# A change to a kernel

A Trainium2 kernel in raw Bass. Each change is traced through the code before it is run; then its result is given, and at the end why.

## The inputs

From the reference program:

~~~python
D_MODEL = 1024
BATCH = 1
SEQ = 512
DEPTH = 1
CHUNK = 64
N_META = 16
EPS = 1e-6
POOL_GROUPS = 4
POOL_WINDOWS = (2, 4, 8, 16)
POOL_WIDTH = D_MODEL // 4
POOL_GDIM = POOL_WIDTH // POOL_GROUPS
CONV_WIDTH = D_MODEL // 4
CONV_KSIZE = 31
FOX_HEADS = 8
FOX_HEAD_DIM = 64
FOX_WIDTH = FOX_HEADS * FOX_HEAD_DIM
Q_BLOCK = 128
N_BRANCH = 3
IN_SPLITS = (POOL_WIDTH, CONV_WIDTH, CONV_WIDTH, FOX_WIDTH, FOX_WIDTH, FOX_WIDTH, FOX_HEADS, N_BRANCH * D_MODEL)
N_IN = sum(IN_SPLITS)
N_GROUPS = 4
EXPERTS_PER_GROUP = 4
N_EXPERTS = N_GROUPS * EXPERTS_PER_GROUP
TOP_K = 2
EXPERT_HIDDEN = D_MODEL // 4
DEPTH_2 = 2
HEAD_DIM = 64
N_HEADS = D_MODEL // HEAD_DIM
A_KV_HEADS = 4
CMP_BLOCK = 32
CMP_STRIDE = 16
CMP_HIDDEN = 256
SEL_BLOCK = 64
N_SELECT = 16
WINDOW_A = 512
QUERY_BLOCK = 128
B_KV_HEADS = 2
WINDOW_B = 128
N_A_LAYERS = max(1, DEPTH_2 // 2)
D_FF = 2816
CONV_WIDTH_2 = 3
ROPE_THETA = 10000.0
NEG = -1e30
FORCE = 1e6
A_IN_COLS = sum(A_SPLIT)
def setup_inputs(seed=0):
    out = dict(first_inputs(seed))
    for name, value in second_inputs(seed + 1).items():
        if name != "x":
            out[name + "_2"] = value
    return out
def setup_inputs(seed=0):
    import zlib
    import numpy as np
    out = dict(_drawn_inputs(seed))
    spreads = {}
    factors = {'pool_b': 4.098,
     'conv_b': 4.715,
     'conv_ln_g': 3.561,
     'conv_ln_b': 4.772,
     'router_g_b': 3.297,
     'router_e_b': 8.0,
     'norm_attn_2': 7.506,
     'norm_ffn_2': 2.764,
     'kv_norm_2': 8.0,
     'b_sinks_2': 20.997,
     'ffn_conv_b_2': 2.81,
     'final_norm_2': 8.075}
    for name, (base, spread) in spreads.items():
        noise = np.random.default_rng([zlib.crc32(name.encode()), seed]).standard_normal(out[name].shape)
        drawn = base * np.exp(spread * noise) if base else spread * noise
        out[name] = jnp.asarray(drawn.astype(out[name].dtype))
    for name, factor in factors.items():
        out[name] = (out[name] * factor).astype(out[name].dtype)
    return out
~~~

## The kernel

This version passes the check below. Parts that the changes do not touch are left out, as marked.

~~~python
from contextlib import ExitStack
import numpy as np
import concourse.bass as bass
from concourse import mybir
F32 = mybir.dt.float32
F32R = mybir.dt.float32r
ALU = mybir.AluOpType
ACT = mybir.ActivationFunctionType
AX = mybir.AxisListType.X
P = 128
D = 1024
C = D // P
# ... lines 13 to 15 left out
QT = SEQ // P
HD = 64
EPS = 1e-6
NEG = -1e30
KC = 8
UNIT = KC * P
# ... lines 22 to 24 left out
N_EXP, EXP_HID = 16, 256
# ... lines 26 to 31 left out
SCALE = HD ** -0.5
# ... lines 33 to 43 left out
SLOTS = 4
AHEAD = 3
PICKS = 2
PAIRED = PICKS * SEQ
TILES = PAIRED // P
# ... lines 49 to 55 stand in the diff
        ("prio", 4), ("eps", 1), ("one", 1), ("slot", TILES), ("bound", TILES - 1), ("expert", N_EXP - 1), ("cell", CELLS),
        ("token", QT), ("cvalid", QT), ("cpos", 2 * CMP_B // 2)]
V0 = {}
N_VEC = 0
for _name, _count in VECS:
    V0[_name] = N_VEC
# ... lines 62 to 65 left out
C0 = {}
N_CONST = 0
for _name, _count in CONSTS:
# ... lines 69 to 75 stand in the diff
R = {}
N_RES = 0
for _name, _count in STAGES:
    R[_name] = N_RES
# ... lines 80 to 92 left out
ITEMS = {"fox": FOX_ITEMS, "nsa0": NSA_ITEMS, "nsa1": NSA_ITEMS, "swa": SWA_ITEMS}
# ... lines 94 to 102 left out
for _name, _items in ITEMS.items():
    A0[_name], Q0[_name], O0[_name], M0[_name] = _a, _q, _o, _m
    _n = len(_items) * CHUNKS[_name]
    _a, _q, _m = _a + _n, _q + CHUNKS[_name], _m + _n * MASKS[_name]
# ... lines 107 to 113 stand in the diff
for _name, _count in ALONE:
    L0[_name] = N_ALONE
    N_ALONE += _count
X0 = {"n1": 0, "n2": C, "na0": 2 * C, "nf0": 3 * C, "na1": 4 * C, "kv": 5 * C, "nf_1": 6 * C}
HID0 = {"pool": 0, "conv": 2, "merge": 4, "ffn0": 12, "ffn1": 12 + FC}
SQ0 = {"n1": 0, "ln": C, "n2": C + 2, "nf1": 2 * C + 2, "nf0": 3 * C + 2, "na1": 4 * C + 2, "nf_1": 5 * C + 2, "nfin": 6 * C + 2}
# ... lines 120 to 125 stand in the diff
    return M_UNITS if c == CELLS - 1 else 6 * c + 10
def hidden_result(c):
    return R["cells"] + (2 * c - 1 if c else 0)
# ... lines 129 to 132 left out
def build(nc, stream, experts, x_in, vecs_in, consts_in, invcnt_in, iota_in, out):
    with ExitStack() as ctx:
        def sb(name, shape, dt=F32):
            return ctx.enter_context(nc.sbuf_tensor(name, shape, dt))
        def sem(name):
            return ctx.enter_context(nc.semaphore(name))
        arena_at = (nc.sbuf_base + 31) // 32 * 32
        sb("arena", [P, 2 * FC * SEQ])
        HIDH = nc.alloc_sbuf_tensor_at("hid_hi", [P, FC * SEQ], F32R, offset=arena_at)
        HIDL = nc.alloc_sbuf_tensor_at("hid_lo", [P, FC * SEQ], F32R, offset=arena_at + FC * SEQ * 4)
        SPARE = nc.alloc_sbuf_tensor_at("spare", [P, C * T1], F32, offset=arena_at)
        raw_at = (nc.sbuf_base + 31) // 32 * 32
        raw = sb("raw", [P, SLOTS, UNIT])
        w_lo = nc.alloc_sbuf_tensor_at("w_lo", [P, SLOTS, UNIT], F32R, offset=raw_at)
        w_hi = sb("w_hi", [P, SLOTS, UNIT], F32R)
        x_at = (nc.sbuf_base + 31) // 32 * 32
        XH = sb("x_hi", [P, C, T1], F32R)
        XL = sb("x_lo", [P, C, T1], F32R)
        H = sb("resid", [P, C, T1])
        ev_at = (nc.sbuf_base + 31) // 32 * 32
        EV = sb("staged", [P, EV_SLOTS, 2 + T1])
        ts_at = (nc.sbuf_base + 31) // 32 * 32
# ... lines 155 to 157 left out
        vecs = sb("vecs", [P, N_VEC])
        consts = sb("consts", [P, N_CONST])
        gate48 = sb("gate48", [P, QT, 3 * NH])
        route = sb("route", [P, 12, QT, 16])
        ones2 = sb("ones_r", [P, P], F32R)
        gain_sq = sb("gain_squares", [P, C])
        one_root = sb("one_root", [P, 1])
# ... lines 165 to 170 stand in the diff
        low = FC * SEQ - C * T1
        cursor = [o_bytes]
        def over(name, shape, dt=F32, at=None):
# ... lines 174 to 192 left out
        glu = over("glu", [P, 2, KS - 1 + T1])
        sig = over("sig", [P, 2, T1])
        inv = over("inv_count", [P, 2, T1])
# ... lines 196 to 217 stand in the diff
            size = 4
            for s in shape[1:]:
                size *= s
            small[0] += -(-size // 32) * 32
            assert small[0] <= arena_at + 88 * KB
            return placed(name, small[0] - -(-size // 32) * 32, shape, dt)
# ... lines 224 to 226 left out
        SOFAR = brief("marks_before", [P, QT + 1, N_EXP])
        PLACE = brief("places", [P, QT, N_EXP])
        CHOSEN = brief("chosen_places", [P, QT, N_EXP])
        SLOT_OF = brief("slots_of_picks", [P, PICKS, QT])
        COUNT = brief("counts", [P, 3, N_EXP])
        CROSS = brief("crossings", [P, N_EXP - 1, TILES - 1])
# ... lines 233 to 239 stand in the diff
        q2_at = cursor[0]
        Q2 = over("q2", [P, 8, SEQ])
        ks_at = cursor[0]
        KSEL = over("k_sel", [P, 2, SEQ])
        KWIN = over("k_win", [P, 2, SEQ])
        VSEL = over("v_sel", [P, QT, 2 * P])
        VWIN = over("v_win", [P, QT, 2 * P])
# ... lines 247 to 265 left out
        PS = ctx.enter_context(nc.psum_tensor("psum", [P, 8, 512], F32))
# ... lines 267 to 278 left out
        lin_done = sem("lin_done")
        lin_free = sem("lin_free")
# ... lines 281 to 286 left out
        silu_done = sem("silu_done")
# ... lines 288 to 296 left out
        dve_ready = sem("dve_ready")
# ... lines 298 to 313 left out
        m_loaded = [sem(f"m_loaded{s}") for s in range(M_SLOTS)]
        iota_loaded = sem("iota_loaded")
        mw_hi = sem("mw_hi")
        m_ready = sem("m_ready")
# ... lines 318 to 331 stand in the diff
        y_hi = sem("y_hi")
        y_lo = sem("y_lo")
        def const(name, width=None, rows=P, start=0):
# ... lines 335 to 339 left out
        def moe_slot(kind, s):
            base, more = {"raw": (raw, raw_more), "hi": (w_hi, w_hi_more), "lo": (w_lo, w_lo_more)}[kind]
            return base[:, s, :] if s < SLOTS else more[:, s - SLOTS, :]
        def pair(r):
            return PS[:, 2 * (r % PAIRS):2 * (r % PAIRS) + 2, :]
# ... lines 345 to 363 left out
        def number(kind, i, n, per=1, count=A0):
# ... lines 365 to 371 left out
        def queries(kind, n):
            half, t = ITEMS[kind][n][0:2]
            q0 = P * t if kind != "fox" else META + P * (t - 1) if t else 0
            return QSTAGE[:, half, q0:q0 + P]
        def keys_of(kind, i, n):
            half, t = ITEMS[kind][n][0:2]
# ... lines 378 to 396 left out
        def values(kind, i, n, width, j):
            half = ITEMS[kind][n][0]
# ... lines 399 to 420 left out
        def out_place(kind, i, n):
            half, t = ITEMS[kind][n][0:2]
# ... lines 423 to 439 left out
        def _(sp):
            sp.dma_start(vecs[:, :], vecs_in).then_inc(vecs_loaded, 16)
            sp.dma_start(consts[:, 0:2 * P], consts_in[:, 0:2 * P]).then_inc(ones_loaded, 16)
            for i in range(4):
                sp.dma_start(H[:, 2 * i:2 * i + 2, :], x_in[:, 2 * i:2 * i + 2, :]).then_inc(x_loaded[i], 16)
            for s in range(SLOTS):
                sp.dma_start(raw[:, s, :], stream[s, :, :]).then_inc(raw_loaded[s], 16)
            sp.dma_start(inv[:, :, :], invcnt_in).then_inc(inv_loaded, 16)
            sp.dma_start(consts[:, 2 * P:], consts_in[:, 2 * P:]).then_inc(consts_loaded, 16)
            first = U["kc"] // SLOTS
            with sp.Fori(1, first) as i:
                for s in range(SLOTS):
                    sp.wait_ge(unit_used, i * SLOTS + (s + 1 - SLOTS))
                    sp.dma_start(raw[:, s, :], stream[i * SLOTS + s, :, :]).then_inc(raw_loaded[s], 16)
            for m in range(M_HID):
# ... lines 455 to 461 stand in the diff
                for u in range(6):
                    m = 6 * c - 2 + u
                    if m >= M_SLOTS:
                        sp.wait_ge(m_used, m + 1 - M_SLOTS)
                    sp.dma_start(moe_slot("raw", m % M_SLOTS), experts[bass.ds((now if u < M_HID else before) + u, 1), :, :].rearrange("o p n -> p (o n)"))\
                      .then_inc(m_loaded[m % M_SLOTS], 16)
            for m in range(M_UNITS - M_OUT, M_UNITS):
# ... lines 469 to 475 stand in the diff
                    sp.wait_ge(unit_used, i * SLOTS + (s + 1 - SLOTS))
                    sp.dma_start(raw[:, s, :], stream[i * SLOTS + s, :, :]).then_inc(raw_loaded[s], 16)
            for n in range(N_UNITS // SLOTS * SLOTS, N_UNITS):
                sp.wait_ge(unit_used, n + 1 - SLOTS)
                sp.dma_start(raw[:, n % SLOTS, :], stream[n, :, :]).then_inc(raw_loaded[n % SLOTS], 16)
            for c in range(0, C, 2):
                sp.wait_ge(h_ready, C + c + 2)
                sp.dma_start(out[:, c:c + 2, :], H[:, c:c + 2, META:T1]).then_inc(stored, 16)
            sp.wait_ge(stored, 16 * C // 2)
        @block.gpsimd
        def _(pool):
# ... lines 487 to 492 left out
            pool.memset(route[:, :, :, :], 0.0).then_inc(pads_zeroed, 1)
            pool.wait_ge(lin_done, L0["gath"] + C)
            for k in range(TILES):
                pool.memset(Y[:, k, :], 0.0).then_inc(y_zeroed, 1)
            pool.wait_ge(lin_done, L0["scat"] + C)
            pool.memset(EV[:, :, 0:2], 0.0).then_inc(pads_zeroed, 1)
        @block.tensor
        def _(pe):
            def take_pair(r):
                if not isinstance(r, int) or r >= PAIRS:
                    pe.wait_ge(lin_free, r - (PAIRS - 1))
            def three(outs_, slot, k, moving, start, stop):
                for p, (wt, part) in enumerate(((w_hi, 0), (w_hi, 1), (w_lo, 0))):
                    for o, m in zip(outs_, moving):
                        last = pe.matmul(o, wt[:, slot, k * P:(k + 1) * P], m[part], start=start and p == 0, stop=stop and p == 2,
                                         skip_group_check=True)
# ... lines 509 to 515 left out
            def unit(n, slot, r, rslot, t, src, ready=None, chunks=range(KC), first=True, last=True, ends=True):
# ... lines 517 to 520 left out
                for j, k in enumerate(chunks):
                    if ready is not None:
                        pe.wait_ge(ready[0], ready[1] + (j + 1) * (ready[2] if len(ready) > 2 else 1))
                    hi, lo = src(j)
                    mm = three(out_of(rslot, t), slot, k, moving_of(hi, lo, t), first and j == 0, last and j == len(chunks) - 1)
                mm.then_inc(unit_used if ends else lin_done, 1)
            def two_units(n, r, t, src, ready):
# ... lines 528 to 530 left out
                for k in range(KC):
                    pe.wait_ge(ready[0], ready[1] + k + 1)
                    hi, lo = src(k)
# ... lines 534 to 539 left out
            def turn(r, source, t):
                take_pair(r)
                tiles = token_tiles1() if t == T1 else [(P * i, 0, P * i, P) for i in range(QT)]
# ... lines 543 to 583 left out
            def attention(kind, results):
                body, depth, lag = len(ITEMS[kind]), DEPTH[kind], LAG[kind]
                nsa, fox = kind in ("nsa0", "nsa1"), kind == "fox"
                def step(i, n):
# ... lines 588 to 624 left out
                    if exists(kind, i, n - lag - 1) and not (meta and exists(kind, i, n - lag)):
# ... lines 626 to 638 left out
                        tiles = len(key_tiles(kind, m))
# ... lines 640 to 726 left out
            pe.wait_ge(dve_ready, 6)
            attention("fox", R["ot1"])
            turn_outputs(R["ot1"], 4, OT1[:, 1:QT + 1, :], T2)
            with pe.Fori(0, 4) as i:
                for m in range(2):
# ... lines 732 to 734 left out
                    pe.wait_ge(hid_ready, HID0["merge"])
                    pe.wait_ge(ev_used, E0["merge"])
# ... lines 737 to 741 left out
            unit(n, n % SLOTS, r, r % PAIRS, T2, x_of(T2), (x_ready, X0["n2"]))
            gathered_sum("n2", T2)
            pe.wait_ge(scaled, 2)
# ... lines 745 to 757 stand in the diff
            pe.matmul(pair(r)[:, 0, 0:QT * N_EXP], const("before"), MARK[:, :, :].rearrange("p t e -> p (t e)"), start=True, stop=False,
                      skip_group_check=True)
# ... lines 760 to 773 stand in the diff
                for i in range(QT):
                    for part, x in enumerate((XTH, XTL)):
                        for half in range(2):
# ... lines 777 to 782 stand in the diff
                    mm = pe.transpose(pair(hidden_result(c))[:, 1, j * P:(j + 1) * P], HE[:, c % 2, j * P:(j + 1) * P], ident)
                mm.then_inc(he_turned, 1)
# ... lines 785 to 808 stand in the diff
                            mm = pe.matmul(pair(r)[:, 0, :], x[:, part, f * P:(f + 1) * P], moe_slot(kind, s)[:, k * 512:(k + 1) * 512],
                                           start=f == 0 and p == 0, stop=f == C - 1 and p == 2, skip_group_check=True)
                    mm.then_inc(m_used, 1)
# ... lines 812 to 825 left out
            pe.wait_ge(tok_ready, TILES)
# ... lines 827 to 894 left out
            gathered_sum("nfin", T2)
        @block.scalar
# ... lines 897 to 903 stand in the diff
            def high_weights(n, i=None, per=0):
                if i is None and n >= N_UNITS:
# ... lines 906 to 911 left out
                act.activation(w_hi[:, slot, :], raw[:, slot, :], ACT.Copy).then_inc(hi_split, 1)
            def by_unit(n):
                act.wait_ge(unit_used, n + 1)
            def alone(l):
                act.wait_ge(lin_done, l + 1)
# ... lines 917 to 967 left out
            def attention(kind, following=None):
# ... lines 969 to 971 left out
                def step(i, n):
# ... lines 973 to 987 left out
                    if exists(kind, i, n - lag):
# ... lines 989 to 993 left out
                        tiles = key_tiles(kind, m)
                        if tiles[-1][2] is None:
                            cp = act.activation(turned_copy(m, P, None)[0:META, :], meta_turned(m), ACT.Copy)
                            tiles = tiles[:-1]
# ... lines 998 to 1049 left out
            def rope_results(name, n0, count, scale_from, between=None):
# ... lines 1051 to 1055 left out
                for n, (c, turned_) in enumerate(order):
# ... lines 1057 to 1061 left out
                    else:
                        by_unit(n0 + c)
                        stage((r0 + n) % PAIRS, e0 + n, (e0 + n) % EV_SLOTS, T2, back=1 if n else 0,
                              scale=SCALE if c >= scale_from else 1.0)
# ... lines 1066 to 1159 left out
            alone(L0["routerT"])
            r = R["routerT"]
            tiles = pair(r)[:, 0, :].rearrange("p (i n) -> p i n", i=QT)
# ... lines 1163 to 1196 stand in the diff
            cell_input(0)
            for c in range(CELLS):
                if c:
                    moe_high(6 * c + 1)
                    moe_high(6 * c + 2)
# ... lines 1202 to 1216 stand in the diff
            output_hi(TILES - 2)
            output_hi(TILES - 1)
            moe_ahead[0] = False
# ... lines 1220 to 1222 left out
            for c in range(C):
                act.wait_ge(lin_free, R["scat"] + c + 1)
# ... lines 1225 to 1228 left out
                act.activation(XH[:, c, META:T1], TS[:, c % 2, 0:T2], ACT.Copy).then_inc(hi_ready, 1)
            for c in range(4):
                r = R["kc"] + c if c < 2 else R["vc"] + c - 2
                if c == 2:
                    act.wait_ge(sq_used, S0["nf1"] + 2)
                    act.activation(TS[:, 2, 0:T2], pair(R["nf1"])[:, 0, :], ACT.Sqrt, bias=vec("eps"), scale=1.0 / D).then_inc(act_done, 1)
# ... lines 1235 to 1237 left out
                act.activation(EO[:, c, :, :], pair(r)[:, 0, :].rearrange("p (n a) -> p a n", a=2), ACT.Copy).then_inc(lin_free, 1)
# ... lines 1239 to 1244 left out
            def keep_tok2(c, ps):
                tiles = ps[:, 0, :].rearrange("p (i n) -> p i n", i=QT)
                if c == 0:
                    act.activation(gate48[:, :, :], tiles[:, :, 0:3 * NH], ACT.Sigmoid).then_inc(lin_free, 1)
                else:
                    v, half = (VSEL, VWIN)[(c - 1) // 2], (c - 1) % 2
# ... lines 1251 to 1281 left out
            def kv_high(c):
                for x in kv_chunks(c):
                    act.wait_ge(y_ready, X0["kv"] + x + 1)
                    act.activation(o_hi(x, T2), TS[:, x % 2, 0:T2], ACT.Copy).then_inc(hi_ready, 1)
# ... lines 1286 to 1298 left out
            act.activation(V3[:, :, :], pair(r + 3)[:, 0, :].rearrange("p (i n) -> p i n", i=QT), ACT.Copy).then_inc(lin_free, 2)
# ... lines 1300 to 1303 left out
            root("nfin", R["nfin"], T2, D)
        @block.vector
        def _(dve):
# ... lines 1307 to 1315 stand in the diff
                    return
                if i is None and n >= U["kc"] and moe_ahead[0]:
                    moe_low(n - U["kc"])
# ... lines 1319 to 1323 left out
            def then(ins):
                steps[0] = steps[0] + 1
                ins.then_inc(dve_step, 1)
                dve.wait_ge(dve_step, steps[0])
# ... lines 1328 to 1379 left out
            def attention(kind):
# ... lines 1381 to 1383 left out
                def step(i, n):
                    if exists(kind, i, n - late):
                        a = number(kind, i, n - late)
                        c, m = home(kind, i, n - late)
                        half, t = ITEMS[kind][m][0:2]
# ... lines 1389 to 1400 left out
                    if exists(kind, i, n):
                        a = number(kind, i, n)
                        half, t = ITEMS[kind][n][0:2]
# ... lines 1404 to 1406 left out
                        own = s[:, keys - width:keys]
# ... lines 1408 to 1427 left out
                    if kind != "fox" and exists(kind, i, n - 2):
# ... lines 1429 to 1434 left out
                        if nsa:
                            half, t, b = ITEMS[kind][m]
# ... lines 1437 to 1579 left out
            with dve.Fori(0, 4) as i:
                for m in range(2):
# ... lines 1582 to 1593 left out
                    hi = HIDH[:, bass.ds(i * (2 * T1) + (C + m) * T1, T2)]
                    lo = HIDL[:, bass.ds(i * (2 * T1) + (low - (C - m) * T1), T2)]
# ... lines 1596 to 1634 left out
            dve.tensor_tensor(less[:, :, 4:8], rest, wide(val[2]), ALU.subtract).then_inc(act_asked, 1)
            dve.wait_ge(act_done, DONE0["router"] + 1)
# ... lines 1637 to 1650 left out
                                   group.unsqueeze(3).to_broadcast([P, NTT, N_GRP, PER_GRP]), ALU.mult))
            def by_group(ap):
                return ap.rearrange("p t (g e) -> p t g e", g=N_GRP)
# ... lines 1654 to 1675 stand in the diff
            then(dve.tensor_copy(counts, pair(r)[:, 1, 0:N_EXP]))
            then(dve.tensor_tensor_scan(upto, consts[:, C0["ones"]:C0["ones"] + 1].to_broadcast([P, N_EXP]), counts, 0.0, ALU.mult, ALU.add))
# ... lines 1678 to 1683 stand in the diff
            for pick in range(PICKS):
                then(dve.tensor_tensor(CHOSEN[:, :, :], PLACE[:, :, :], PICK[:, pick, :, :], ALU.mult))
                then(dve.tensor_reduce(SLOT_OF[:, pick, :], CHOSEN[:, :, :], AX, ALU.add))
            dve.wait_ge(iota_loaded, 16)
            for i in range(QT):
# ... lines 1689 to 1694 stand in the diff
            then(dve.tensor_tensor(CROSS[:, :, :], under[:, 1:N_EXP].unsqueeze(2).to_broadcast([P, inner, TILES - 1]),
                                   row("bound", TILES - 1).unsqueeze(1).to_broadcast([P, inner, TILES - 1]), ALU.is_ge))
# ... lines 1697 to 1703 left out
            dve.tensor_copy(WALK[:, :, 0:CELLS], CELL[:, :, :]).then_inc(walk_ready, 1)
            own, after = (OWN[:, k, :, :] for k in range(2))
            slot = row("slot", TILES).unsqueeze(2).to_broadcast([P, TILES, N_EXP])
# ... lines 1707 to 1727 stand in the diff
            def hidden_lo(c):
# ... lines 1729 to 1738 stand in the diff
                if c == 0:
                    dve.wait_ge(y_zeroed, TILES)
# ... lines 1741 to 1746 left out
            def output_lo(k):
                dve.wait_ge(y_hi, k + 1)
                dve.tensor_tensor(YL[:, k, :], Y[:, k, :], YH[:, k, :].bitcast(F32), ALU.subtract).then_inc(y_lo, 1)
            def slot_tokens(k):
                dve.tensor_scalar(TOK[k // 4][:, k % 4, :], IOTA[:, 0:SEQ], TOKEN[:, k:k + 1], None, ALU.is_equal).then_inc(tok_ready, 1)
            for c in range(CELLS):
                if c:
                    moe_low(6 * c + 1)
# ... lines 1755 to 1767 stand in the diff
            freed(CELLS - 1)
            dve.wait_ge(m_used, hidden_done(CELLS - 1))
# ... lines 1770 to 1776 left out
            def next_input(c):
                if c:
                    add_both(c - 1)
                dve.wait_ge(lin_free, R["scat"] + c + 1)
# ... lines 1781 to 1785 left out
                dve.tensor_tensor(XL[:, c, META:T1], TS[:, c % 2, 0:T2], XH[:, c, META:T1].bitcast(F32), ALU.subtract).then_inc(x_ready, 1)
# ... lines 1787 to 1798 left out
                dve.tensor_tensor(H[:, c, META:T1], H[:, c, META:T1], pair(R["scat"] + c)[:, 0, :], ALU.add).then_inc(lin_free, 1)
# ... lines 1800 to 1981 left out
    half = HD // 2
# ... lines 1983 to 1998 left out
        lo = HD * (g % 2)
# ... lines 2000 to 2014 left out
        lo = HD * (g % 2)
# ... lines 2016 to 2030 left out
~~~

## The check

Each version is built for the chip and then run in the instruction-level simulator with its race detector on. The run must end, and the outputs must be finite and agree with the reference within bounds. A version can fail by a data race, a semaphore race, a deadlock, NaN or inf, wrong values, a read of memory that it has not written, or a refusal by the build. The simulator fills memory that was never written with NaN and refuses most reads of bytes that still belong to an earlier tile.

## Change 1, to the kernel above

~~~diff
--- before.py
+++ after.py
@@ -49,7 +49,9 @@
 CELLS = TILES + N_EXP - 1
 M_HID, M_OUT = 4, 2
 M_UNITS = CELLS * (M_HID + M_OUT)
-M_SLOTS = 6
+M_SLOTS = 8
+M_SPLIT = 5
+FOUND = 2 * N_EXP + 4
 VECS = [("norm1", 8), ("norm2", 8), ("final1", 8), ("attn0", 8), ("ffn0", 8), ("kv", 8), ("attn1", 8), ("ffn1", 8),
         ("final2", 8), ("pool_b", 2), ("pool_s", 2), ("conv_b", 2), ("ln_g", 2), ("ln_b", 2), ("conv_w", 2 * KS),
         ("bforget", 1), ("fw0", 2 * FC * 4), ("fw1", 2 * FC * 4), ("sink", NH), ("rbias", N_GRP + N_EXP),
@@ -69,7 +71,7 @@
     C0[_name] = N_CONST
     N_CONST += _count
 STAGES = [("n1", 1), ("in1", 11), ("pool", 2), ("v1", 8), ("ln", 1), ("k1a", 1), ("lnv", 1), ("k1b", 3), ("ot1", 4), ("merge", 48), ("wo1", 8),
-          ("n2", 1), ("router", 1), ("routerT", 1), ("xt", QT), ("rank", 1), ("slots", 1), ("gath", C), ("cells", 2 * CELLS), ("scat", C),
+          ("n2", 1), ("router", 1), ("routerT", 1), ("xt", 2 * QT), ("rank", 1), ("gath", C), ("slots", 1), ("cells", 2 * CELLS), ("scat", C),
           ("kc", 2), ("nf1", 1), ("vc", 2), ("tok2", 10), ("cmp", 7), ("rope2", 24), ("wo2", 8),
           ("nf0", 1), ("ffn0_in", 2 * FC), ("ffn0_out", 8), ("na1", 1), ("q3", 16), ("kv3", 4), ("wo3", 8),
           ("nf_1", 1), ("ffn1_in", 2 * FC), ("ffn1_out", 8), ("nfin", 1)]
@@ -107,7 +109,7 @@
     _o += _n // 3 if _items is NSA_ITEMS else _n
 def at(i, stride, base=0):
     return i * stride + base
-ALONE = [("pool", 2), ("v1", 4), ("ln", 1), ("ot1", 4), ("merge", 16), ("routerT", 1), ("xt", QT), ("rank", 1), ("slots", 1), ("gath", C), ("scat", C), ("tok2", 5), ("cmp", 3),
+ALONE = [("pool", 2), ("v1", 4), ("ln", 1), ("ot1", 4), ("merge", 16), ("routerT", 1), ("xt", 2 * QT), ("rank", 1), ("gath", C), ("slots", 1), ("scat", C), ("tok2", 5), ("cmp", 3),
          ("rope2", 12), ("q3", 8), ("k3", 1), ("v3", 1)]
 L0 = {}
 N_ALONE = 0
@@ -120,6 +122,13 @@
 SUMS = {"n1": 2, "ln": 2, "n2": 2, "nf1": 2, "nf0": 2, "na1": 2, "nf_1": 2, "nfin": 2}
 S0 = {_name: sum(list(SUMS.values())[:_i]) for _i, _name in enumerate(SUMS)}
 ADD0 = {_name: _i * (C - 2) for _i, _name in enumerate(("n1", "n2", "nf0", "na1", "nf_1", "nfin"))}
+def split_before(m):
+    if m < M_HID:
+        return m
+    step, u = divmod(m + 2, 6)
+    return M_SPLIT * step - 1 + u - (u > M_HID) if m < M_UNITS - M_OUT else M_SPLIT * CELLS - 1 + (m == M_UNITS - 1) * 0
+def split_unit(m):
+    return m < M_UNITS and (m < M_HID or (m + 2) % 6 != M_HID if m < M_UNITS - M_OUT else m == M_UNITS - 1)
 def hidden_done(c):
     return M_HID if c == 0 else 6 * c + 2
 def output_done(c):
@@ -165,6 +174,7 @@
         one_exp = sb("one_exp", [P, 1])
         stat = sb("stat", [P, 3, len(NSA_ITEMS)])
         WSLOT = sb("slot_weight", [P, TILES, N_EXP])
+        RSLOT = sb("slot_root", [P, TILES])
         TOKEN = sb("slot_token", [P, TILES])
         WALK = sb("cell_walk", [P, 2, CELLS + 1], mybir.dt.int32)
         o_bytes, end_bytes = C * T1 * 4, 2 * FC * SEQ * 4 - C * T1 * 4
@@ -196,22 +206,22 @@
         def placed(name, offset, shape, dt=F32):
             return nc.alloc_sbuf_tensor_at(name, shape, dt, offset=offset)
         KB = 1024
-        XGH = placed("x_slots_hi", arena_at, [P, TILES, D], F32R)
+        XG = placed("x_slots", arena_at, [P, TILES, D])
         XTH = placed("x_token_hi", arena_at + 32 * KB, [P, QT, D], F32R)
         XTL = placed("x_token_lo", arena_at + 48 * KB, [P, QT, D], F32R)
         GAT = placed("slot_of_token", arena_at + 64 * KB, [P, QT, PAIRED], F32R)
-        XGL = placed("x_slots_lo", x_at, [P, TILES, D], F32R)
         YH = placed("y_slots_hi", arena_at, [P, TILES, D], F32R)
         Y = placed("y_slots", arena_at + 32 * KB, [P, TILES, D])
         YL = placed("y_slots_lo", arena_at + 32 * KB, [P, TILES, D], F32R)
-        raw_more = placed("raw_more", arena_at + 64 * KB, [P, M_SLOTS - SLOTS, UNIT])
-        w_lo_more = placed("w_lo_more", arena_at + 64 * KB, [P, M_SLOTS - SLOTS, UNIT], F32R)
-        w_hi_more = placed("w_hi_more", arena_at + 72 * KB, [P, M_SLOTS - SLOTS, UNIT], F32R)
-        XC = [placed("x_cell_even", arena_at + 80 * KB, [P, 2, D], F32R), placed("x_cell_odd", ev_at, [P, 2, D], F32R)]
+        raw_more = placed("raw_more", x_at, [P, M_SLOTS - SLOTS, UNIT])
+        w_lo_more = placed("w_lo_more", x_at, [P, M_SLOTS - SLOTS, UNIT], F32R)
+        w_hi_more = placed("w_hi_more", x_at + 16 * KB, [P, M_SLOTS - SLOTS, UNIT], F32R)
+        XC = [placed("x_cell_even", ev_at, [P, 2, D], F32R), placed("x_cell_odd", arena_at + 80 * KB, [P, 2, D], F32R)]
         TOK = [placed("token_of_slot_a", arena_at + 80 * KB, [P, 4, SEQ], F32R), placed("token_of_slot_b", ev_at, [P, 4, SEQ], F32R)]
         HE = placed("cell_hidden", ts_at, [P, 2, EXP_HID])
-        HTH = placed("cell_hidden_hi", ts_at + 2 * KB, [P, 2, 2, P], F32R)
-        HTL = placed("cell_hidden_lo", ts_at + 4 * KB, [P, 2, 2, P], F32R)
+        HT = placed("cell_hidden_turned", ts_at + 2 * KB, [P, 2, P])
+        HTH = placed("cell_hidden_hi", ts_at + 3 * KB, [P, 2, P], F32R)
+        HTL = placed("cell_hidden_lo", ts_at + 4 * KB, [P, 2, P], F32R)
         IOTA = placed("iota", sq_at, [P, PAIRED])
         small = [arena_at + 80 * KB]
         def brief(name, shape, dt=F32):
@@ -233,7 +243,7 @@
         ORDER = brief("crossing_order", [P, N_EXP - 1])
         PAST = brief("experts_past", [P, CELLS, N_EXP - 1])
         CELL = brief("cell_of", [P, 2, CELLS])
-        COMB = brief("comb_parts", [P, QT, 2 * N_EXP + 2], F32R)
+        COMB = brief("comb_parts", [P, QT, FOUND], F32R)
         OWN = brief("slot_expert", [P, 2, TILES, N_EXP])
         RSTD = brief("token_root", [P, QT])
         cursor[0] = o_bytes
@@ -318,14 +328,15 @@
         m_used = sem("m_used")
         walk_ready = sem("walk_ready")
         ident_copied = sem("ident_copied")
-        xt_hi = sem("xt_hi")
+        weights_placed = sem("weights_placed")
         gat_ready = sem("gat_ready")
-        gathered_hi = sem("gathered_hi")
         y_zeroed = sem("y_zeroed")
         cell_x = sem("cell_x")
+        x_hi_ready = sem("x_hi_ready")
         he_ready = sem("he_ready")
         he_turned = sem("he_turned")
         ht_hi = sem("ht_hi")
+        ht_copied = sem("ht_copied")
         ht_ready = sem("ht_ready")
         y_added = sem("y_added")
         tok_ready = sem("tok_ready")
@@ -455,7 +466,7 @@
                 sp.wait_ge(unit_used, U["kc"] + m + 1 - SLOTS)
                 sp.dma_start(moe_slot("raw", m), experts[m, :, :]).then_inc(m_loaded[m], 16)
             sp.wait_ge(walk_ready, 1)
-            sp.wait_ge(lin_done, L0["gath"] + C)
+            sp.wait_ge(lin_done, L0["xt"] + 2 * QT)
             for c in range(1, CELLS):
                 before = sp.value_load(WALK[0:1, 1, c - 1:c], min_val=0, max_val=6 * (N_EXP - 1))
                 now = sp.value_load(WALK[0:1, 1, c:c + 1], min_val=0, max_val=6 * (N_EXP - 1))
@@ -469,7 +480,7 @@
                 sp.wait_ge(m_used, m + 1 - M_SLOTS)
                 sp.dma_start(moe_slot("raw", m % M_SLOTS), experts[6 * N_EXP + m - M_UNITS, :, :]).then_inc(m_loaded[m % M_SLOTS], 16)
             for s in range(SLOTS):
-                sp.wait_ge(m_used, M_UNITS - M_SLOTS + 1 + s)
+                sp.wait_ge(m_used, (M_UNITS - 1 - s) // M_SLOTS * M_SLOTS + s + 1)
                 sp.dma_start(raw[:, s, :], stream[first * SLOTS + s, :, :]).then_inc(raw_loaded[s], 16)
             with sp.Fori(first + 1, N_UNITS // SLOTS) as i:
                 for s in range(SLOTS):
@@ -745,13 +756,13 @@
             turn(R["routerT"], spare(0, T2), T2)
             pe.wait_ge(ident_copied, 1)
             for i in range(QT):
-                r = R["xt"] + i
-                take_pair(r)
-                for c in range(C):
-                    for part, x in enumerate((XH, XL)):
+                for part, x in enumerate((XH, XL)):
+                    r = R["xt"] + 2 * i + part
+                    take_pair(r)
+                    for c in range(C):
                         mm = pe.matmul(pair(r)[:, c // 4, c % 4 * P:(c % 4 + 1) * P], x[:, c, META + i * P:META + (i + 1) * P], IDM[:, :],
-                                       start=part == 0, stop=part == 1, skip_group_check=True)
-                mm.then_inc(lin_done, 1)
+                                       start=True, stop=True)
+                    mm.then_inc(lin_done, 1)
             pe.wait_ge(dve_ready, 7)
             r = R["rank"]
             take_pair(r)
@@ -760,14 +771,8 @@
             sofar = SOFAR[:, :, :].rearrange("p t e -> p (t e)")
             pe.matmul(pair(r)[:, 0, 0:QT * N_EXP], const("ones"), sofar[:, 0:QT * N_EXP], start=False, stop=True, skip_group_check=True)
             pe.matmul(pair(r)[:, 1, 0:N_EXP], const("ones"), sofar[:, QT * N_EXP:], start=True, stop=True).then_inc(lin_done, 1)
-            r = R["slots"]
-            take_pair(r)
-            pe.wait_ge(gat_ready, QT + 1)
-            for k in range(TILES):
-                for i in range(QT):
-                    mm = pe.matmul(pair(r)[:, 0, k * 34:(k + 1) * 34], GAT[:, i, k * P:(k + 1) * P], COMB[:, i, :], start=i == 0, stop=i == QT - 1,
-                                   skip_group_check=True)
-            mm.then_inc(lin_done, 1)
+            pe.wait_ge(gat_ready, QT)
+            pe.wait_ge(lin_free, R["rank"])
             for c in range(C):
                 r = R["gath"] + c
                 take_pair(r)
@@ -777,6 +782,14 @@
                             mm = pe.matmul(pair(r)[:, half, :], x[:, i, c * P:(c + 1) * P], GAT[:, i, half * 512:(half + 1) * 512],
                                            start=i == 0 and part == 0, stop=i == QT - 1 and part == 1, skip_group_check=True)
                 mm.then_inc(lin_done, 1)
+            r = R["slots"]
+            take_pair(r)
+            pe.wait_ge(gat_ready, QT + 1)
+            for k in range(TILES):
+                for i in range(QT):
+                    mm = pe.matmul(pair(r)[:, 0, k * FOUND:(k + 1) * FOUND], GAT[:, i, k * P:(k + 1) * P], COMB[:, i, :], start=i == 0,
+                                   stop=i == QT - 1, skip_group_check=True)
+            mm.then_inc(lin_done, 1)
             def turn_hidden(c):
                 pe.wait_ge(he_ready, c + 1)
                 for j in range(2):
@@ -785,24 +798,30 @@
             def cell_outputs(c):
                 r, b = output_result(c), c % 2
                 take_pair(r)
+                pe.wait_ge(ht_copied, c + 1)
+                m = output_done(c) - M_OUT
+                s = m % M_SLOTS
+                pe.wait_ge(m_loaded[s], 16 * (m // M_SLOTS + 1))
+                for half in range(2):
+                    mm = pe.matmul(pair(r)[:, half, :], HT[:, b, :], moe_slot("raw", s)[:, half * 512:(half + 1) * 512], start=True, stop=False,
+                                   skip_group_check=True)
+                mm.then_inc(m_used, 1)
+                m, s = m + 1, (m + 1) % M_SLOTS
                 pe.wait_ge(ht_ready, c + 1)
-                for j in range(M_OUT):
-                    m = output_done(c) - M_OUT + j
-                    s = m % M_SLOTS
-                    pe.wait_ge(m_ready, m + 1)
-                    for p, (kind, hidden) in enumerate((("hi", HTH), ("hi", HTL), ("lo", HTH))):
-                        for half in range(2):
-                            mm = pe.matmul(pair(r)[:, half, :], hidden[:, b, j, :], moe_slot(kind, s)[:, half * 512:(half + 1) * 512],
-                                           start=j == 0 and p == 0, stop=j == M_OUT - 1 and p == 2, skip_group_check=True)
-                    mm.then_inc(m_used, 1)
+                pe.wait_ge(m_ready, split_before(m) + 1)
+                for p, (kind, hidden) in enumerate((("hi", HTH), ("hi", HTL), ("lo", HTH))):
+                    for half in range(2):
+                        mm = pe.matmul(pair(r)[:, half, :], hidden[:, b, :], moe_slot(kind, s)[:, half * 512:(half + 1) * 512],
+                                       start=False, stop=p == 2, skip_group_check=True)
+                mm.then_inc(m_used, 1)
             for c in range(CELLS):
                 r, x = hidden_result(c), XC[c % 2]
                 take_pair(r)
-                pe.wait_ge(cell_x, 2 * c + 2)
+                pe.wait_ge(cell_x, c + 1)
                 for u in range(M_HID):
                     m = hidden_done(c) - M_HID + u
                     s = m % M_SLOTS
-                    pe.wait_ge(m_ready, m + 1)
+                    pe.wait_ge(m_ready, split_before(m) + 1)
                     for k in range(2):
                         f = 2 * u + k
                         for p, (kind, part) in enumerate((("hi", 0), ("hi", 1), ("lo", 0))):
@@ -897,7 +916,7 @@
         def _(act):
             moe_ahead = [True]
             def moe_high(m):
-                if m < M_UNITS:
+                if split_unit(m):
                     s = m % M_SLOTS
                     act.wait_ge(m_loaded[s], 16 * (m // M_SLOTS + 1))
                     act.activation(moe_slot("hi", s), moe_slot("raw", s), ACT.Copy).then_inc(mw_hi, 1)
@@ -1163,34 +1182,41 @@
             for slot, a, w in ((0, 0, N_GRP), (1, N_GRP, N_EXP)):
                 act.activation(route[:, slot, :, 0:w], tiles[:, :, a:a + w], ACT.Copy)
             act.activation(RSTD[:, :], tiles[:, :, 32], ACT.Copy).then_inc(lin_free, 1)
+            def turned_input(i, part):
+                alone(L0["xt"] + 2 * i + part)
+                act.activation((XTH, XTL)[part][:, i, :], pair(R["xt"] + 2 * i + part).rearrange("p a n -> p (a n)"), ACT.Copy).then_inc(lin_free, 1)
+            for part in range(2):
+                turned_input(0, part)
             act.wait_ge(act_asked, 5)
             act.activation(route[:, 4, :, 0:8], route[:, 3, :, 0:8], ACT.Exp).then_inc(act_done, 1)
-            act.wait_ge(lin_free, r + 1)
-            for i in range(QT):
-                alone(L0["xt"] + i)
-                act.activation(XTH[:, i, :], pair(R["xt"] + i).rearrange("p a n -> p (a n)"), ACT.Copy, scale=RSTD[:, i:i + 1]).then_inc(xt_hi, 1)
+            for i in range(1, QT):
+                for part in range(2):
+                    turned_input(i, part)
             for c in range(C):
                 alone(L0["gath"] + c)
-                act.activation(XGH[:, :, c * P:(c + 1) * P], pair(R["gath"] + c).rearrange("p a (k n) -> p (a k) n", k=4), ACT.Copy)\
-                   .then_inc(gathered_hi, 1)
+                act.activation(XG[:, :, c * P:(c + 1) * P], pair(R["gath"] + c).rearrange("p a (k n) -> p (a k) n", k=4), ACT.Copy).then_inc(lin_free, 1)
+            for m in range(4, 7):
+                moe_high(m)
+            tile_of = [None] * CELLS
             def cell_input(c):
                 if c == 0:
                     act.wait_ge(lin_free, R["gath"] + C)
                     act.wait_ge(walk_ready, 1)
                     tile = 0
                 else:
-                    tile = act.value_load(WALK[0:1, 0, c:c + 1], min_val=0, max_val=TILES - 1)
+                    tile = tile_of[c] = act.value_load(WALK[0:1, 0, c:c + 1], min_val=0, max_val=TILES - 1)
+                if c == 1:
+                    act.wait_ge(weights_placed, 1)
                 if c > 1:
                     act.wait_ge(m_used, hidden_done(c - 2))
-                for part, x in enumerate((XGH, XGL)):
-                    act.activation(XC[c % 2][:, part, :], x[:, :, :].rearrange("p k n -> p (k n)")[:, bass.ds(tile * D, D)], ACT.Copy)\
-                       .then_inc(cell_x, 1)
+                act.activation(XC[c % 2][:, 0, :], XG[:, :, :].rearrange("p k n -> p (k n)")[:, bass.ds(tile * D, D)], ACT.Copy).then_inc(x_hi_ready, 1)
             def hidden_hi(c):
                 act.wait_ge(he_turned, c + 1)
                 if c > 1:
                     act.wait_ge(m_used, output_done(c - 2))
-                act.activation(HTH[:, c % 2, :, :], pair(hidden_result(c))[:, 1, 0:EXP_HID].rearrange("p (j n) -> p j n", j=2), ACT.Copy)\
-                   .then_inc(ht_hi, 1)
+                tiles = pair(hidden_result(c))[:, 1, 0:EXP_HID]
+                act.activation(HT[:, c % 2, :], tiles[:, 0:P], ACT.Copy).then_inc(ht_copied, 1)
+                act.activation(HTH[:, c % 2, :], tiles[:, P:2 * P], ACT.Copy).then_inc(ht_hi, 1)
             def output_hi(k):
                 act.wait_ge(y_added, k + N_EXP)
                 act.activation(YH[:, k, :], Y[:, k, :], ACT.Copy).then_inc(y_hi, 1)
@@ -1202,15 +1228,21 @@
                     hidden_hi(c - 1)
                 if c + 1 < CELLS:
                     cell_input(c + 1)
-                if c:
-                    moe_high(6 * c + 3)
-                moe_high(6 * c + 4)
+                for m in range(6 * c + 3, 6 * c + 5):
+                    if c:
+                        moe_high(m)
                 act.wait_ge(m_used, hidden_done(c))
+                if c == 0:
+                    act.wait_ge(lin_free, R["slots"] + 1)
+                    act.wait_ge(weights_placed, 1)
+                tile = 0 if c == 0 else tile_of[c]
                 if c > 1:
                     act.wait_ge(he_turned, c - 1)
-                act.activation(HE[:, c % 2, :], pair(hidden_result(c))[:, 0, 0:EXP_HID], ACT.Silu).then_inc(silu_done, 1)
-                moe_high(6 * c + 5)
-                moe_high(6 * c + 6)
+                act.activation(HE[:, c % 2, :], pair(hidden_result(c))[:, 0, 0:EXP_HID], ACT.Silu, scale=RSLOT[:, bass.ds(tile, 1)])\
+                   .then_inc(silu_done, 1)
+                if c:
+                    moe_high(6 * c + 5)
+                    moe_high(6 * c + 6)
                 if c >= N_EXP + 1:
                     output_hi(c - N_EXP - 1)
             hidden_hi(CELLS - 1)
@@ -1307,9 +1339,9 @@
             steps = [0]
             moe_ahead = [True]
             def moe_low(m):
-                if m < M_UNITS:
+                if split_unit(m):
                     s = m % M_SLOTS
-                    dve.wait_ge(mw_hi, m + 1)
+                    dve.wait_ge(mw_hi, split_before(m) + 1)
                     dve.tensor_tensor(moe_slot("lo", s), moe_slot("raw", s), moe_slot("hi", s).bitcast(F32), ALU.subtract).then_inc(m_ready, 1)
             def low_weights(n, i=None, per=0):
                 if i is None and n >= N_UNITS:
@@ -1654,22 +1686,15 @@
             for pick, top in enumerate((top1, top2)):
                 dve.tensor_tensor(by_group(PICK[:, pick, :, :]), top.unsqueeze(2).to_broadcast([P, NTT, N_GRP, PER_GRP]),
                                   group.unsqueeze(3).to_broadcast([P, NTT, N_GRP, PER_GRP]), ALU.mult)
-                then(dve.tensor_copy(COMB[:, :, 2 * N_EXP + pick], vecs[:, V0["token"]:V0["token"] + QT]))
+            then(dve.memset(SOFAR[:, 0, :], 0.0))
             then(dve.tensor_tensor(MARK[:, :, :], PICK[:, 0, :, :], PICK[:, 1, :, :], ALU.add))
-            then(dve.memset(SOFAR[:, 0, :], 0.0))
             for i in range(QT):
                 ins = dve.tensor_tensor(SOFAR[:, i + 1, :], SOFAR[:, i, :], MARK[:, i, :], ALU.add)
                 if i < QT - 1:
                     then(ins)
                 else:
                     ins.then_inc(dve_ready, 1)
-            comb = route[:, 11, :, :]
-            then(dve.tensor_copy(COMB[:, :, 0:N_EXP], comb))
-            dve.tensor_tensor(COMB[:, :, N_EXP:2 * N_EXP], comb, COMB[:, :, 0:N_EXP].bitcast(F32), ALU.subtract).then_inc(gat_ready, 1)
-            for i in range(QT):
-                dve.wait_ge(xt_hi, i + 1)
-                dve.scalar_tensor_tensor(out=XTL[:, i, :], in0=pair(R["xt"] + i).rearrange("p a n -> p (a n)"), scalar=RSTD[:, i:i + 1],
-                                         in1=XTH[:, i, :].bitcast(F32), op0=ALU.mult, op1=ALU.subtract).then_inc(lin_free, 1)
+            dve.wait_ge(dve_ready, 7)
             dve.wait_ge(lin_done, L0["rank"] + 1)
             r = R["rank"]
             counts, upto, under = (COUNT[:, k, :] for k in range(3))
@@ -1678,6 +1703,7 @@
             then(dve.tensor_tensor(under, upto, counts, ALU.subtract))
             def tiled(ap, n=QT):
                 return ap.unsqueeze(1).to_broadcast([P, n, N_EXP])
+            dve.wait_ge(lin_free, r)
             dve.tensor_tensor(PLACE[:, :, :], pair(r)[:, 0, 0:QT * N_EXP].rearrange("p (t e) -> p t e", t=QT), tiled(under), ALU.add)\
                .then_inc(lin_free, 1)
             dve.wait_ge(lin_free, r + 1)
@@ -1689,6 +1715,13 @@
                 then(dve.tensor_scalar(GAT[:, i, :], IOTA[:, :], SLOT_OF[:, 0, i:i + 1], None, ALU.is_equal))
                 dve.scalar_tensor_tensor(out=GAT[:, i, :], in0=IOTA[:, :], scalar=SLOT_OF[:, 1, i:i + 1], in1=GAT[:, i, :].bitcast(F32),
                                          op0=ALU.is_equal, op1=ALU.add).then_inc(gat_ready, 1)
+            comb = route[:, 11, :, :]
+            dve.tensor_copy(COMB[:, :, 2 * N_EXP], vecs[:, V0["token"]:V0["token"] + QT])
+            dve.tensor_copy(COMB[:, :, 2 * N_EXP + 1], vecs[:, V0["token"]:V0["token"] + QT])
+            dve.tensor_copy(COMB[:, :, 2 * N_EXP + 2], RSTD[:, :])
+            then(dve.tensor_copy(COMB[:, :, 0:N_EXP], comb))
+            dve.tensor_tensor(COMB[:, :, 2 * N_EXP + 3], RSTD[:, :], COMB[:, :, 2 * N_EXP + 2].bitcast(F32), ALU.subtract)
+            dve.tensor_tensor(COMB[:, :, N_EXP:2 * N_EXP], comb, COMB[:, :, 0:N_EXP].bitcast(F32), ALU.subtract).then_inc(gat_ready, 1)
             def row(name, n):
                 return vecs[:, V0[name]:V0[name] + n]
             inner = N_EXP - 1
@@ -1707,21 +1740,31 @@
             then(dve.tensor_tensor(own, slot, tiled(under, TILES), ALU.is_ge))
             then(dve.tensor_tensor(after, slot, tiled(upto, TILES), ALU.is_ge))
             then(dve.tensor_tensor(own, own, after, ALU.subtract))
+            for m in range(4, 7):
+                moe_low(m)
+            def cell_input(c):
+                tile = 0
+                if c:
+                    tile = tile_of[c] = dve.value_load(WALK[0:1, 0, c:c + 1], min_val=0, max_val=TILES - 1)
+                dve.wait_ge(x_hi_ready, c + 1)
+                dve.tensor_tensor(XC[c % 2][:, 1, :], XG[:, :, :].rearrange("p k n -> p (k n)")[:, bass.ds(tile * D, D)],
+                                  XC[c % 2][:, 0, :].bitcast(F32), ALU.subtract).then_inc(cell_x, 1)
+            tile_of = [0] * CELLS
+            dve.wait_ge(lin_free, R["gath"] + C)
+            cell_input(0)
             dve.wait_ge(lin_done, L0["slots"] + 1)
-            found = pair(R["slots"])[:, 0, 0:TILES * 34].rearrange("p (k n) -> p k n", k=TILES)
+            found = pair(R["slots"])[:, 0, 0:TILES * FOUND].rearrange("p (k n) -> p k n", k=TILES)
             then(dve.tensor_copy(TOKEN[:, :], found[:, :, 2 * N_EXP]))
             then(dve.tensor_copy(after, found[:, :, 0:N_EXP]))
-            dve.tensor_tensor(after, after, found[:, :, N_EXP:2 * N_EXP], ALU.add).then_inc(lin_free, 1)
+            then(dve.tensor_tensor(after, after, found[:, :, N_EXP:2 * N_EXP], ALU.add))
+            then(dve.tensor_copy(RSLOT[:, :], found[:, :, 2 * N_EXP + 2]))
+            dve.tensor_tensor(RSLOT[:, :], RSLOT[:, :], found[:, :, 2 * N_EXP + 3], ALU.add).then_inc(lin_free, 1)
             dve.wait_ge(lin_free, R["slots"] + 1)
-            then(dve.tensor_tensor(WSLOT[:, :, :], own, after, ALU.mult))
-            for c in range(C):
-                dve.wait_ge(gathered_hi, c + 1)
-                dve.tensor_tensor(XGL[:, :, c * P:(c + 1) * P], pair(R["gath"] + c).rearrange("p a (k n) -> p (a k) n", k=4),
-                                  XGH[:, :, c * P:(c + 1) * P].bitcast(F32), ALU.subtract).then_inc(lin_free, 1)
-            tile_of = [None] * CELLS
+            then(dve.tensor_tensor(own, own, after, ALU.mult))
+            dve.tensor_tensor(WSLOT[:, :, :], own, RSLOT[:, :].unsqueeze(2).to_broadcast([P, TILES, N_EXP]), ALU.mult).then_inc(weights_placed, 1)
+            dve.wait_ge(weights_placed, 1)
             def hidden_gate(c):
                 dve.wait_ge(silu_done, c + 1)
-                tile_of[c] = dve.value_load(WALK[0:1, 0, c:c + 1], min_val=0, max_val=TILES - 1)
                 dve.scalar_tensor_tensor(out=HE[:, c % 2, :], in0=pair(hidden_result(c))[:, 0, EXP_HID:2 * EXP_HID],
                                          scalar=WSLOT[:, :, :].rearrange("p k e -> p (k e)")[:, bass.ds(tile_of[c] * (N_EXP - 1) + c, 1)],
                                          in1=HE[:, c % 2, :], op0=ALU.mult, op1=ALU.mult).then_inc(he_ready, 1)
@@ -1729,10 +1772,11 @@
                 dve.wait_ge(ht_hi, c + 1)
                 if c > 1:
                     dve.wait_ge(m_used, output_done(c - 2))
-                dve.tensor_tensor(HTL[:, c % 2, :, :], pair(hidden_result(c))[:, 1, 0:EXP_HID].rearrange("p (j n) -> p j n", j=2),
-                                  HTH[:, c % 2, :, :].bitcast(F32), ALU.subtract).then_inc(ht_ready, 1)
+                dve.tensor_tensor(HTL[:, c % 2, :], pair(hidden_result(c))[:, 1, P:2 * P], HTH[:, c % 2, :].bitcast(F32), ALU.subtract)\
+                   .then_inc(ht_ready, 1)
             def freed(c):
                 dve.wait_ge(ht_ready, c + 1)
+                dve.wait_ge(ht_copied, c + 1)
                 dve.sem_inc(lin_free, 1)
             def output_add(c):
                 dve.wait_ge(m_used, output_done(c))
@@ -1755,13 +1799,18 @@
                     moe_low(6 * c + 2)
                     hidden_lo(c - 1)
                     freed(c - 1)
+                if c + 1 < CELLS:
+                    cell_input(c + 1)
+                if c:
                     moe_low(6 * c + 3)
-                moe_low(6 * c + 4)
+                    moe_low(6 * c + 4)
                 if c > 1:
                     output_add(c - 2)
-                moe_low(6 * c + 5)
+                if c:
+                    moe_low(6 * c + 5)
                 hidden_gate(c)
-                moe_low(6 * c + 6)
+                if c:
+                    moe_low(6 * c + 6)
                 if c >= N_EXP + 1:
                     output_lo(c - N_EXP - 1)
             hidden_lo(CELLS - 1)
~~~

### Trace

1. Hunks in order.
 - `M_SLOTS` goes 6→8; `FOUND` = 2·16+4 = 36.
 - `xt` becomes 8 results; `gath` now precedes `slots` in both `STAGES` and `ALONE`.
 - `split_before` and `split_unit` renumber `mw_hi` and `m_ready`.
 - `RSLOT` is new, 32 bytes per partition.
 - `XG` replaces `XGH`/`XGL`; the extra weight slots move to `x_at`; `XC` swaps places; `HT` is new.
 - `COMB` has 36 columns.
 - Semaphores `weights_placed`, `x_hi_ready` and `ht_copied` come; `xt_hi` and `gathered_hi` go.
 - SP waits change.
 - PE: `xt` per part, `gath` before `slots`, and an unsplit fp32 unit in `cell_outputs`.
 - ScalarE: both turned parts, `XG`, and Silu with a scale.
 - VectorE: `COMB` moved, low input per cell, `RSLOT` and `WSLOT`.

2. Unit numbering. CELLS = 8+15 = 23, M_UNITS = 138. `split_before`: m=0..3 give 0..3. For m=4, divmod(6,6) = (1,0) gives 4; m=7 gives 7. m=8 has u=4 and is unsplit; m=9 gives 5−1+5−1 = 8; m=10 gives 9. m=135 gives (22,5), so 113. m=136 is unsplit and m=137 gives 114. The split units count 0..114 without gap. ScalarE issues `for m in range(4, 7)`, then 7..12 at c=1, 13..18 at c=2. VectorE issues the same sequence. Units 0..2 come from `high_weights`/`low_weights`, whose bodies are partly left out, and unit 3 from the direct calls `moe_high(3)` and `moe_low(3)`; the old loop also began at 6·0+4 = 4. The counts agree.

3. Does the raw unit read overwritten bytes? The first output unit of cell c is 6c+8, so (m+2)%6 = 4, exactly the excluded one; 136 is excluded too. `w_lo` aliases `raw`, but `moe_low` skips that unit. PE waits `m_loaded[s]` at 16·(m//8+1). For m=8 that is slot 0, value 32. The DMA of m waits `m_used` ≥ m−7, so a slot's earlier PE reader is finished. Only one DMA per slot semaphore is in flight. Closed.

4. Refill after the cells: `(M_UNITS - 1 - s) // M_SLOTS * M_SLOTS + s + 1` gives 137, 138, 131, 132 for s=0..3. The last units in those slots are 136, 137, 130, 131. All match.

5. Extra slots over XH/XL. `raw_more` is 4·1024·4 = 16384 bytes at `x_at`, and `w_hi_more` the next 16384, ending at 32768. XH plus XL take 33792 when T1=528. Are they still read? The last printed PE reads are the `xt` matmuls, and SP has `sp.wait_ge(lin_done, L0["xt"] + 2 * QT)`, the count after all eight. ScalarE's write to `w_hi_more` follows `m_loaded`. XH is next written after `lin_free` reaches `R["scat"] + c + 1`, behind every cell. Closed.

6. `xt` and `lin_free`. ScalarE frees all eight results in order. VectorE adds `dve.wait_ge(lin_free, r)` before freeing `rank`, so the rank increment cannot stand in for an xt one. PE waits `gat_ready` ≥ 4, issued after VectorE's `lin_free` ≥ r+1, plus `pe.wait_ge(lin_free, R["rank"])`. XTH and XTL are therefore written before `gath` reads them. The slots increment comes after VectorE waits `R["gath"] + C`. No mixed increments are found. Adding four results keeps r%4 for the later stages.

7. Could XTL, now written by ScalarE, clobber something VectorE still uses at arena+48..64 KB? The printed small router buffers lie from arena+80 KB, and `route` is separate. PICK and MARK are declared on lines left out. No printed line puts a live buffer in that range.

8. Each part's transpose uses start and stop true on disjoint columns. The Trainium skill's PSUM page says `first_mm` clears bits, not data, so earlier columns survive. XH and XL are transposed separately and `gath` sums them, giving x without its root.

9. `COMB`. All 36 columns are written: 0..15, 16..31, 32, 33, 34, 35. Column 35 reads column 34 after the `then` on the following copy; the wait on that later instruction covers the earlier copy on VectorE's strict FIFO queue. RSTD was written before routerT's free, and VectorE has waited `lin_free` past it. PE's slots matmul waits `gat_ready` QT+1. 8·36 = 288 columns fit a bank of 512. The named small buffers shown, SOFAR through RSTD, sum to about 4.8 KB of 8 KB; COMB grew by 32 bytes.

10. `pool` clears Y (arena+32..64 KB) after `L0["gath"] + C`. GAT, still needed by slots, lies at 64..80 KB, and the weight slots have left that place. Closed.

11. `XC`. Cell 0 uses `ev_at`, cell 1 arena+80 KB, which holds COMB and OWN. ScalarE waits `weights_placed` for c==1; that increment is on the last reader of OWN, after `lin_done` of slots. VectorE writes the low half only after `x_hi_ready`. For c>1, ScalarE's `m_used` ≥ hidden_done(c−2) orders both writers. TOK reuses both places after `dve.wait_ge(m_used, hidden_done(CELLS - 1))`, and the swap does not matter there.

12. YH overlays XG, which VectorE now reads too. `output_hi(k)` waits `y_added` k+16, thus output_add(k+15), which VectorE issues in iteration k+17 after cell_input(k+18). Cells from k+16 onward have tile ≥ c−15 ≥ k+1, so tile k is dead. Closed.

13. Scaling. Silu takes RSLOT as scale; the up half is multiplied by WSLOT = weight·RSLOT. Both projections receive the root once. RSLOT is the sum of columns 34 and 35. Each RSLOT step is under `then` or the `lin_free` wait before use. ScalarE waits `lin_free` slots+1 and `weights_placed` before its first Silu. The index tile·15+c is tile·16+(c−tile), as before.

14. HT, HTH and HTL take 1 KB each at 2, 3 and 4 KB, without overlap. PE's first unit starts both halves, the second accumulates with start false and stops at p==2. Both fp32 operands are legal SBUF inputs. `freed` gains `ht_copied`, so the pair is released after both ScalarE reads. VectorE's bank 1 read waits `ht_hi`, issued behind the HT copy, so no collision appears.

15. Deadlock. Start: SP needs `walk_ready`, which VectorE gives before `moe_low(4)`; ScalarE reaches `moe_high(4)` after gath, which needs only GAT. VectorE cell_input(0) waits ScalarE, which needs walk and gath only. ScalarE cell_input(1) waits `weights_placed`, reached after slots, before any cell is required. Middle: moe_high(6c+4) needs `m_used` 6c−3, the first output unit of c−2, whose HT and frees come by iteration c−1. DVE cell_input(c+1) waits ScalarE's cell_input(c+1), behind hidden_hi(c−1), whose HE gate was in the prior iteration. Last: cell_input is guarded by c+1<CELLS. No cycle is found.

16. WALK is read by VectorE's `value_load` first for cell 1, after `weights_placed`, later than its write. More tile values stay live, though the number of loads does not grow (22 instead of 23).

17. Nothing found fails. The riskiest new access is the weight DMA over XH/XL, closed by SP's xt wait; XTL's earlier write rests partly on declarations that are left out. The forecast is a pass.

Verdict before the run: it passes the check (chance of passing: 82 in 100).

### Result

The version passed the check. It also gave the right result on a Trainium2 chip.

## Why change 1 passed

A near version failed with a data race:

~~~text
PsumBankConflict: PSUM bank conflict (core 0): DVE READ(psum) and the earlier Activation READ(psum) both use PSUM bank 3, partitions 0-31, and nothing orders them: the earlier instruction is Activation instruction #352 and engine DVE is only synchronized with Activation instructions through #351.
Prior Instruction I-10096 : ACT Activation out=[dt.float32@cell_hidden_turned_80_set:[[256, 128], [1, 128]]] in=[dt.float32@psum_set+1536:[[4096, 128], [1, 128]], 0, 1, 0] func=ActivationFunctionType.Copy  update:S[ht_copied]++1
[cut]
~~~

From that version to this one:

~~~diff
--- before.py
+++ after.py
@@ -1216,6 +1216,6 @@
                     act.wait_ge(m_used, output_done(c - 2))
                 tiles = pair(hidden_result(c))[:, 1, 0:EXP_HID]
+                act.activation(HT[:, c % 2, :], tiles[:, 0:P], ACT.Copy).then_inc(ht_copied, 1)
                 act.activation(HTH[:, c % 2, :], tiles[:, P:2 * P], ACT.Copy).then_inc(ht_hi, 1)
-                act.activation(HT[:, c % 2, :], tiles[:, 0:P], ACT.Copy).then_inc(ht_copied, 1)
             def output_hi(k):
                 act.wait_ge(y_added, k + N_EXP)
@@ -1704,4 +1704,5 @@
             def tiled(ap, n=QT):
                 return ap.unsqueeze(1).to_broadcast([P, n, N_EXP])
+            dve.wait_ge(lin_free, r)
             dve.tensor_tensor(PLACE[:, :, :], pair(r)[:, 0, 0:QT * N_EXP].rearrange("p (t e) -> p t e", t=QT), tiled(under), ALU.add)\
                .then_inc(lin_free, 1)
~~~

The easiest place to break was the second PSUM half of `pair(hidden_result(c))`. ScalarE now reads it twice in `hidden_hi`, once into `HT` and once into `HTH`. VectorE then reads the same bank in `hidden_lo`, and of its waits only `dve.wait_ge(ht_hi, c + 1)` orders it after ScalarE's reads of this result.

In this version the `HT` copy is issued first. The `HTH` copy, which carries `ht_hi`, comes second. ScalarE's queue is strict FIFO by the PSUM page, so a wait met by `ht_hi` also covers the `HT` read.

The near version had the two lines the other way round. It also lacked `dve.wait_ge(lin_free, r)` before the `PLACE` add; that wait comes before any cell and cannot order the read in the message. Its message names the `HT` copy: the output is `cell_hidden_turned`, the update is `S[ht_copied]++1`, and the input is `psum_set+1536`, which is 3 × 512 and so bank 3. That copy is Activation #352, while VectorE was ordered only through #351, likely the `HTH` copy. The VectorE read is not named; it is likely the subtraction in `hidden_lo`. `freed` also waits on `ht_copied`, but only after that subtraction has been issued, so it orders the pair's release and not this read.

The rule is in the message and on the PSUM page: two engines may not access one bank and quadrant unordered, even when both read. The page reports error 1004 and wrong data for such reads on trn2. The near version on a chip: not run.

The trace in hindsight. Step 14 decided it: the bank 1 read "waits `ht_hi`, issued behind the HT copy", which is exactly what the near version lacked.

Step 15 has two false phrases. "gath, which needs only GAT": PE also waits `pe.wait_ge(lin_free, R["rank"])` and reads XTH and XTL. "needs walk and gath only": ScalarE first runs `moe_high` for units 4 to 6, which wait on `m_loaded`. Neither opens a cycle, and the run ended.

Steps 2 and 7 rested in part on left-out lines: the bodies of `high_weights` and `low_weights`, and the places of PICK and MARK. The pass shows no fault from either in this run. The live tile values of step 16 were likewise accepted by the build.

To carry over. When one PSUM result gets a second ScalarE read, check that VectorE's waits before touching that bank cover the last ScalarE read in issue order, for instance by an increment on that read or on a later activation, since a read against a read in one bank and quadrant still conflicts.
